# A change to a kernel

A Trainium2 kernel in Tile. Each change is traced through the code before it is run; then its result is given, and at the end why.

## The inputs

From the reference program:

~~~python
D_MODEL = 1024
BATCH = 1
SEQ = 256
DEPTH = 2
DEC_BATCH = 8
DEC_SEQ = 4
PAST_LEN = 2048
PAGE_SIZE = 128
N_EVEN = (DEPTH + 1) // 2
N_ODD = DEPTH // 2
N_SUB = 3
EPS = 1e-6
A_HEADS = 8
A_KV_HEADS = 2
A_HEAD_DIM = 64
A_GROUP = A_HEADS // A_KV_HEADS
WINDOW = 128
ROPE_THETA = 500000.0
ROT_DIM = A_HEAD_DIM // 4
B_WIDTH = D_MODEL // 2
B_BLOCKS = 8
B_BLOCK_DIM = B_WIDTH // B_BLOCKS
CONV_W = 4
RG_C = 8.0
C_HEADS = 8
C_KEY_DIM = D_MODEL // C_HEADS
C_VAL_DIM = D_MODEL // C_HEADS
C_CHUNK = 32
D_FF = ((8 * D_MODEL // 3 + 127) // 128) * 128
A_Q = A_HEADS * A_HEAD_DIM
A_KV = A_KV_HEADS * A_HEAD_DIM
EVEN_IN = A_Q + 2 * A_KV + 2 * B_WIDTH
EVEN_MIX = A_Q + B_WIDTH
C_HK = C_HEADS * C_KEY_DIM
ODD_MIX = C_HEADS * C_VAL_DIM
ODD_IN = 2 * C_HK + 2 * ODD_MIX
kernel_name = 'hybrid_swa_rglru_hgrn2_macaron_step'
~~~

The reference program's inputs, by name, type and shape:

~~~text
x_prompt: float32 [1, 256, 1024]
x_sample: float32 [8, 4, 1024]
c_prompt: float32 [1, 1024]
c_sample: float32 [8, 1024]
cache_k_win: float32 [1, 8, 128, 2, 64]
cache_v_win: float32 [1, 8, 128, 2, 64]
state_conv_rglru: float32 [1, 8, 3, 512]
state_h_rglru: float32 [1, 8, 512]
state_s_hgrn: float32 [1, 8, 8, 128, 128]
norm_pre: float32 [2, 3, 1024]
norm_post: float32 [2, 3, 1024]
ada_w: float32 [2, 3, 1024, 3072]
ada_b: float32 [2, 3, 3072]
ffn1_w_in: float32 [2, 1024, 5632]
ffn1_w_out: float32 [2, 2816, 1024]
ffn2_w_in: float32 [2, 1024, 5632]
ffn2_w_out: float32 [2, 2816, 1024]
even_w_in: float32 [1, 1024, 1792]
even_w_out: float32 [1, 1024, 1024]
attn_sinks: float32 [1, 8]
rg_conv_w: float32 [1, 4, 512]
rg_conv_b: float32 [1, 512]
rg_wa: float32 [1, 8, 64, 64]
rg_ba: float32 [1, 512]
rg_wx: float32 [1, 8, 64, 64]
rg_bx: float32 [1, 512]
rg_lambda: float32 [1, 512]
odd_w_in: float32 [1, 1024, 4096]
odd_w_out: float32 [1, 1024, 1024]
hgrn_lb_logits: float32 [2, 1024]
hgrn_gnorm: float32 [1, 128]
~~~

## The kernel

This version passes the check below. Parts that the changes do not touch are left out, as marked.

~~~python
from contextlib import ExitStack
import numpy as np
import concourse.bass as bass
import concourse.tile as tile
from concourse import mybir
from concourse._compat import with_exitstack
F32 = mybir.dt.float32
F32R = mybir.dt.float32r
I32 = mybir.dt.int32
AF = mybir.ActivationFunctionType
OP = mybir.AluOpType
AX = mybir.AxisListType
D = 1024
NT = 288
NPR = 256
NSQ = 8
TS = 4
NB = 8
FB = 22
SW = 7
PW = 316
CW = 312
X0 = 259
# ... lines 24 to 40 stand in the diff
    nc = tc.nc
# ... lines 42 to 52 stand in the diff
        while q and q[0][1] < clk["t"]:
            q.pop(0)
        i = 0
        while i < len(q) and q[i][0] < r + c:
            r = max(r, q[i][1])
            i += 1
# ... lines 59 to 71 stand in the diff
        def __getattr__(self, name):
            f = getattr(self.e, name)
            if "dma" in name:
                return f
# ... lines 76 to 82 stand in the diff
            out = kw.get("out", args[0] if args else None)
            ins = list(args[0 if "out" in kw else 1:]) + [v for q, v in kw.items() if q not in ("out", "accum_out")]
            ins = [v for v in ins if hasattr(v, "tensor")]
# ... lines 86 to 110 stand in the diff
    mp = ctx.enter_context(tc.tile_pool(name="mp", bufs=3))
    wp = ctx.enter_context(tc.tile_pool(name="wp", bufs=3))
    bp = ctx.enter_context(tc.tile_pool(name="bp", bufs=27))
    tp = ctx.enter_context(tc.tile_pool(name="tp", bufs=8))
    sp = ctx.enter_context(tc.tile_pool(name="sp", bufs=4))
    ps = ctx.enter_context(tc.tile_pool(name="ps", bufs=4, space=bass.MemoryType.PSUM))
    def flat(name, dt=F32):
        return bp.tile([128, 2 * PW], dt, tag="b", name=name)
    def dbl(name, dt=F32, w=NT):
        return flat(name, dt).rearrange("p (c t) -> p c t", c=2)[:, :, :w]
    def tmp(name, w=NT):
        return tp.tile([128, PW], F32, tag="t", name=name)[:, :w]
    def small(name, shape, tag=None, bufs=None):
        return sp.tile(shape, F32, tag=tag or "s%d" % int(np.prod(shape[1:])), name=name, bufs=bufs)
# ... lines 125 to 131 left out
    for b in range(0, NB, 4):
        SY.dma_start(x[:, b:b + 4, :], I["xT"][:, b * NT:(b + 4) * NT].rearrange("p (b t) -> p b t", b=4))
    at = 0
    def take(n):
        nonlocal at
        at += n
        return sm[:, at - n:at]
    adab = take(144)
    gpre = take(48)
    gpost = take(48)
    cw = take(16)
    cb, ba, bx, lam = take(4), take(4), take(4), take(4)
    sinkp = take(8)
    sinks = take(2)
# ... lines 146 to 157 stand in the diff
    V.memset(ones, 1.0)
    def warm(n):
        p = aux_ps("warm")[:, :128]
        for _ in range(n):
            T.matmul(p, lhsT=ones, rhs=ones, start=True, stop=True)
    warm(WARM[0])
    eps = cp.tile([128, 1], F32, name="eps")
    V.memset(eps, EPS)
    gph = cp.tile([128, 48], F32, name="gph")
    for i in range(NSUB):
        V.tensor_scalar(out=gph[:, 8 * i:8 * i + 8], in0=gpost[:, 8 * i:8 * i + 8],
                        scalar1=1.0 if i % 3 == 1 else 0.5, scalar2=None, op0=OP.mult)
    last_table = [None]
    NOSYNC = mybir.DependencyInfo(mybir.DependencyClass.NoSync, mybir.DependencyReason.DATA)
    def act(out, in_, f, **kw):
        r = A.activation(out, in_, f, **kw)
        if last_table[0] is not None:
            tc.add_manual_dep(r.ins, last_table[0], NOSYNC, reason="activation table order")
        last_table[0] = r.ins.name
        return r
    def after(r, prior):
        tc.add_manual_dep(r.ins, prior.ins.name, NOSYNC, reason="order")
# ... lines 180 to 186 stand in the diff
                return self.add(r)
            return call
        def add(self, r):
            if self.last is not None:
                after(r, self.last)
            self.last = r
            return r
    sc = cT
    act(sc, cT, AF.Silu)
    sides = []
    def dma_eta(nbytes, free=0.0):
        clk["dma"] = max(clk["dma"], clk["t"] + 1.2, free + 1.2) + nbytes / 0.36e6
        return clk["dma"] + 1.0
    def side(gen, *aps):
        sides.append([max(clk["t"], ready(*aps)), gen])
    def run_sides():
        moved = True
        while moved:
            moved = False
            for e in list(sides):
                if e[0] <= clk["t"]:
                    clk["step"] = clk["t"]
                    r = next(e[1], False)
                    if r is False:
                        sides.remove(e)
                    elif r is None:
                        e[0] = clk["step"] + 0.12
                    elif isinstance(r, float):
                        e[0] = clk["t"] + r
                    else:
# ... lines 217 to 226 stand in the diff
            split_some(1)
            ada_pace()
    def drain():
        while sides:
            run_sides()
            if sides:
                fill(min(e[0] for e in sides))
    def fill(t):
        while clk["t"] + GAP < t and ada_ready():
            ada_next()
        clk["t"] = max(clk["t"], t)
    units = []
    for i in range(NSUB):
# ... lines 240 to 249 left out
    def load_to(u):
        while len(raws) <= min(u, len(units) - 1):
            raw = wp.tile([128, 2048], F32, tag="raw", name="raw", bufs=RAW)
            SY.dma_start(raw, units[len(raws)])
            n = 2 * (len(raws) - RAW) + 1
            avail[raw.tensor.name] = dma_eta(1 << 20, ready(*splits[n]) if 0 <= n < len(splits) else 0.0)
            raws.append(raw)
# ... lines 257 to 275 left out
    def split_some(steps):
        rest[0] -= steps
        if rest[0] <= 0 and len(splits) < min(oldest[0] + HL, nhalf):
            split_to(len(splits))
            rest[0] = REST
    def mm3(out, w, o, hk, first, last):
        wh, wl = w[0][:, o:o + 128], w[1][:, o:o + 128]
        T.matmul(out, lhsT=wh, rhs=hk[:, 0, :], start=first, stop=False)
        T.matmul(out, lhsT=wh, rhs=hk[:, 1, :], start=False, stop=False)
        T.matmul(out, lhsT=wl, rhs=hk[:, 0, :], start=False, stop=last)
    def proj_in(n, hk, done, first=None):
        outer = OUTER
        early = 2 if first else outer
        ws = [get_w(False) for _ in range(early)]
        oldest[0] = wat[0] - outer if not first else 0
        rest[0] = SPARE
# ... lines 292 to 298 stand in the diff
            for j in js:
                T.matmul(pp[j], lhsT=ws[j][0][:, o:o + 128], rhs=hk[k][:, 1, :], start=False, stop=k == NB - 1)
        for k in range(NB):
            if first:
                first(k)
            if k == NB - 1 and early < outer:
                js = range(early, outer)
                ws += [get_w(False) for _ in js]
                oldest[0] = 0
                for j in js:
                    for w, h in ((0, 0), (0, 1), (1, 0)):
                        for q in range(k):
                            T.matmul(pp[j], lhsT=ws[j][w][:, 128 * q:128 * q + 128], rhs=hk[q][:, h, :],
# ... lines 312 to 326 left out
    def proj_out(nk, hk, done, late):
        for b in range(NB):
            p = aux_ps(f"y{b}")[:, :NT]
            for k in range(nk):
                o = (b * nk + k) % 8
                if o == 0:
                    w = get_w()
                    until(*w)
                if b == 0:
                    until(hk[k])
                mm3(p, w, 128 * o, hk[k], k == 0, k == nk - 1)
                if b == NB - 1 and k == nk - 3:
                    late()
                yield
            done(b, p)
    def split_x(src, hk):
        A.activation(hk[:, 0, :], src, AF.Copy)
        V.tensor_tensor(out=hk[:, 1, :], in0=src, in1=hk[:, 0, :].bitcast(F32), op=OP.subtract)
# ... lines 345 to 357 stand in the diff
            mods[i] = (mp.tile([128, 24, 9], F32, tag="mod", name=f"mod{i}", bufs=3),
                       mp.tile([128, 8, 9], F32, tag="modA", name=f"modA{i}", bufs=3),
# ... lines 360 to 365 stand in the diff
        ada_load_to(n)
# ... lines 367 to 403 stand in the diff
    def ada_plan(goal, span):
        goal = min(goal, len(chunks))
        left = goal - ada_st["n"]
        ada_st["rate"] = span / left if left > 0 else None
        ada_st["goal"] = goal
        ada_st["limit"] = goal + NCH
        ada_st["next"] = clk["t"] + (ada_st["rate"] or 0)
    def ada_pace():
        if ada_st["rate"] and clk["t"] >= ada_st["next"] and ada_st["n"] < ada_st["goal"] and ada_ready():
# ... lines 413 to 419 stand in the diff
    def table(f):
        act(small("tab", [128, 1]), eps, f)
    def seqs(a):
        return a[:, NPR:NT].rearrange("p (s t) -> p s t", t=TS)
    def seqb(m):
        return m[:, 1:9].unsqueeze(2).to_broadcast([128, NSQ, TS])
    def rsqrt(ms, n, name):
        u, w = tmp(name), tmp(name + "w")
        V.tensor_scalar(out=w, in0=ms, scalar1=1.0 / n, scalar2=EPS, op0=OP.mult, op1=OP.add)
        act(u, ms, AF.Abs_reciprocal_sqrt, bias=eps, scale=1.0 / n)
        V.tensor_tensor(out=w, in0=w, in1=u, op=OP.mult)
        V.scalar_tensor_tensor(out=w, in0=w, scalar=-0.5, in1=u, op0=OP.mult, op1=OP.mult)
        V.scalar_tensor_tensor(out=u, in0=w, scalar=1.5, in1=u, op0=OP.add, op1=OP.mult)
        return u
    def narrow(name):
        return small(name, [128, NG], tag="nr", bufs=8)
# ... lines 436 to 450 stand in the diff
        clk["xw"] = w
        if prior:
            yield 12.0
        t0 = flat("xsq")[:, :2 * NT]
        for b in range(0, NB, 2):
            t = flat("xsq")[:, :2 * NT] if b else t0
            r = A.activation(t, x[:, b:b + 2, :].rearrange("p c t -> p (c t)"), AF.Square)
            if prior:
                after(r, prior)
            if b:
                (G if prior else V).tensor_tensor(out=t0, in0=t0, in1=t, op=OP.add)
        yield
        p = aux_ps("xms")[:, :NG]
        for c in range(2):
            sums(p, t0[:, NT * c:NT * c + NT], c == 0, c == 1)
        V.tensor_scalar(out=w, in0=p, scalar1=1.0 / D, scalar2=EPS, op0=OP.mult, op1=OP.add)
    def h_tiles():
        hk = [mp.tile([128, 2, NT], F32R, tag=f"h{b}", name=f"h{b}", bufs=1) for b in range(NB)]
        return hk, tp.tile([128, NB, NSQ, TS], F32, tag="hs", name="hs", bufs=1)
# ... lines 470 to 495 left out
    def pre(i, iv, update, v, a):
        mod, mA, _ = mods[i]
        hk, hs = h_tiles()
        spans = {0: 1, 1: 1, 2: 2, 4: 2, 6: 2}
        t = {}
        for b in range(NB + 1):
# ... lines 502 to 513 left out
            if n:
                s_shift(b, n, mod, hs, v)
# ... lines 516 to 520 left out
    def pre_first():
        mod, mA, _ = mod_of(0)
        hk, hs = h_tiles()
        st = {}
        adab1 = cp.tile([128, 8], F32, name="adab1")
        V.tensor_scalar(out=adab1, in0=adab[:, 8:16], scalar1=1.0, scalar2=None, op0=OP.add)
# ... lines 527 to 553 stand in the diff
        def finish(c):
            pt = aux_ps("adaT")
            for q in range(2):
                T.matmul(pt[:, 9 * q:9 * q + 9], lhsT=st[c][:, 128 * q:128 * q + 128], rhs=fold, start=True, stop=True)
            V.tensor_scalar(out=mA[:, c, :], in0=pt[:, 9:18], scalar1=adab1[:, c:c + 1], scalar2=gpre[:, c:c + 1],
                            op0=OP.add, op1=OP.mult)
            V.tensor_scalar(out=mod[:, c, :], in0=pt[:, 0:9], scalar1=adab[:, c:c + 1], scalar2=None, op0=OP.add)
            t = h_scale(c, mA, st["iv"], V)
            h_high(hk[c], c, t, mod, A)
            s_scale(c, 1, mA, hs, V)
            s_mult(c, 1, st["iv"], hs, V)
            s_shift(c, 1, mod, hs, V)
            s_high(hk, c, hs, A)
            h_low(hk[c], c, t, mod, V)
            s_low(hk, c, hs, V)
        def before(k):
            if k == 0:
                for _ in x_stats():
                    pass
                ada(0)
# ... lines 574 to 583 stand in the diff
                finish(0)
                ada(2)
                finish(1)
            if k + 3 < NB:
                warm(WARM[3] if k else WARM[4])
                ada(k + 3)
            if k + 2 < NB:
                finish(k + 2)
            elif k == NB - 2:
                ada_st["n"] = NC0
                ada_plan(NCH + NC0, SPAN[0])
                tick = small("tick", [128, 1], tag="tick", bufs=1)
                clk["pool"] = G.tensor_copy(tick, mA[:, NB - 1, 0:1])
# ... lines 597 to 601 left out
    def out_proj(i, nk, hk):
        mG = mods[i][2]
        final = i == NSUB - 1
        yg = []
        ss = tp.tile([128, 3, NT], F32, tag="yss", name="yss", bufs=1)
        st = {}
        ns = 1 if final else 3
        dv, da, dg = Chain(V), Chain(A), Chain(G)
        def done(b, p):
            v, a = (dv, da) if b == NB - 1 else (V, A)
            ts = [ss[:, q, :] if b == 0 else tmp(f"ysq{q}") for q in range(ns)]
            a.activation(ts[0], p, AF.Square)
# ... lines 614 to 629 stand in the diff
                    e.tensor_tensor(out=ss[:, q, :], in0=ss[:, q, :], in1=ts[q], op=OP.add)
            st[b] = ts
        def late():
            if not final:
                ada_need(NCH * (i + 1) + NC0)
            st["y"] = aux_ps("yms")[:, :NG]
            acc = [ss[:, q, :] for q in range(ns)]
            sums(st["y"], acc[0], True, False)
            sums(st["y"], st[NB - 2][0], False, False)
            if not final:
                st["x"] = aux_ps("xyms")
                for t in (acc, st[NB - 2]):
# ... lines 642 to 667 stand in the diff
                SY.dma_start(O["x"][:, (b - 1) * NT:(b + 1) * NT], x[:, b - 1:b + 1, :].rearrange("p b t -> p (b t)"))
        if final:
            da.activation(ivs, iv, AF.Copy)
            for b in range(NB):
# ... lines 672 to 687 stand in the diff
            side(x_stats(da.last))
        return hk
    def ffn(hk, first=None):
        g2 = []
        st = {}
        def done(j, p):
            if j % 2 == 0:
                s = tmp("fs")
                act(s, p, AF.Silu)
                st["s"] = s
            else:
                m = st["s"]
# ... lines 700 to 708 left out
    def softplus_neg():
        n, e, z, z2, acc = [cp.tile([128, 4], F32, name=f"sp_{q}") for q in "nezqa"]
        V.tensor_scalar(out=n, in0=lam, scalar1=-1.0, scalar2=None, op0=OP.mult)
        V.tensor_tensor(out=e, in0=n, in1=lam, op=OP.max)
        act(e, e, AF.Exp, scale=-1.0)
        V.tensor_scalar(out=z, in0=e, scalar1=2.0, scalar2=None, op0=OP.add)
        V.reciprocal(z, z)
        V.tensor_tensor(out=z, in0=z, in1=e, op=OP.mult)
        V.tensor_tensor(out=z2, in0=z, in1=z, op=OP.mult)
# ... lines 718 to 721 left out
        V.tensor_tensor(out=acc, in0=acc, in1=z, op=OP.mult)
        V.tensor_scalar(out=n, in0=n, scalar1=0.0, scalar2=None, op0=OP.max)
        V.tensor_tensor(out=acc, in0=acc, in1=n, op=OP.add)
        V.tensor_scalar(out=sp8, in0=acc, scalar1=-8.0, scalar2=None, op0=OP.mult)
        V.tensor_scalar(out=sp16, in0=acc, scalar1=-16.0, scalar2=None, op0=OP.mult)
    def rope(p, dst, cos, sin, after=None):
# ... lines 728 to 731 left out
        T.matmul(pr, lhsT=rot, rhs=xs, start=True, stop=True)
        V.tensor_tensor(out=dst, in0=xs, in1=cos, op=OP.mult)
        V.tensor_tensor(out=xs, in0=pr, in1=sin, op=OP.mult)
        V.tensor_tensor(out=dst, in0=dst, in1=xs, op=OP.add)
        if after:
            after()
    def transposes(src, cols, name):
        pt = aux_ps(name)
# ... lines 740 to 743 left out
    def token_major(src, name):
        pt = transposes(src, TOK3, name)
# ... lines 746 to 753 left out
        V.scalar_tensor_tensor(out=s, in0=pss, scalar=0.125, in1=mask.unsqueeze(1).to_broadcast([128, hg, nk]),
                               op0=OP.mult, op1=OP.add)
        mx = small("mx", [128, hg])
        V.tensor_reduce(out=mx, in_=s, axis=AX.X, op=OP.max)
        V.tensor_tensor(out=mx, in0=mx, in1=sink, op=OP.max)
        V.tensor_scalar(out=mx, in0=mx, scalar1=-1.0, scalar2=None, op0=OP.mult)
# ... lines 760 to 763 left out
        V.tensor_tensor(out=es, in0=sink, in1=mx, op=OP.add)
        act(es, es, AF.Exp)
        V.tensor_tensor(out=den, in0=den, in1=es, op=OP.add)
        V.reciprocal(den, den)
        V.tensor_tensor(out=s, in0=s, in1=den.unsqueeze(2).to_broadcast([128, hg, nk]), op=OP.mult)
        return s
    def even_mixer(hk):
# ... lines 771 to 807 left out
        mix = [None] * NB
# ... lines 809 to 814 left out
        def att_prompt(n, g0, op, last):
# ... lines 816 to 827 left out
            for kv in range(2):
                r = slice(64 * kv, 64 * kv + 64)
                pt = aux_ps("pT")
# ... lines 831 to 849 left out
        def att_sample():
# ... lines 851 to 868 left out
            for kv in range(2):
                r = slice(64 * kv, 64 * kv + 64)
                pt = transposes(ss[kv][:, 0, :], TOK3, "pTs2")
# ... lines 872 to 916 left out
        def gated():
            left[0] -= 1
            if left[0]:
                return
            for u in range(2):
                act(gxd[u], gxd[u], AF.Gelu_apprx_tanh)
            table(AF.Abs_reciprocal_sqrt)
            for b in range(4):
                gx = gxd[b // 2][:, b % 2, :]
                hs = xcd[b // 2][:, b % 2, :]
                o = tmp("ob")
                V.tensor_tensor(out=o[:, :NPR], in0=gx[:, :NPR], in1=hs[:, :NPR], op=OP.mult)
                V.tensor_tensor(out=seqs(o), in0=seqs(gx), in1=groups(hs, X0 - 1)[:, :, 1:1 + TS], op=OP.mult)
                mix[b] = dbl(f"m{b}", F32R)
                split_x(o, mix[b])
# ... lines 932 to 981 left out
    oml = cp.tile([128, 8], F32, name="oml")
    def lower_bound():
        m, e0, e1 = [cp.tile([128, 8], F32, name=f"lb_{q}") for q in "mab"]
        l0, l1 = lbl[:, 0:8], lbl[:, 8:16]
        V.tensor_tensor(out=m, in0=l0, in1=l1, op=OP.max)
        V.tensor_tensor(out=e0, in0=l0, in1=m, op=OP.subtract)
        V.tensor_tensor(out=e1, in0=l1, in1=m, op=OP.subtract)
        act(e0, e0, AF.Exp)
        act(e1, e1, AF.Exp)
        V.tensor_tensor(out=m, in0=e0, in1=e1, op=OP.add)
        V.reciprocal(m, m)
        V.tensor_tensor(out=e0, in0=e0, in1=m, op=OP.mult)
        V.tensor_tensor(out=e1, in0=e1, in1=m, op=OP.mult)
# ... lines 995 to 1000 stand in the diff
        acc = dbl("acc")
        S0 = [[flat(f"S0{c}")[:, :512] for c in range(2)] for _ in range(2)]
        for a in range(2):
            for c in range(2):
                G.dma_start(S0[a][c], I["s0"][2 * p + a][:, 512 * c:512 * (c + 1)])
        yield [Kp, Qp]
        for a in range(2):
            d = aux_ps("dg")
            for i in range(2):
                c = slice(128 * i, 128 * i + 128)
                T.matmul(d[:, c], lhsT=Kp[:, a, c], rhs=Qp[:, a, c], start=True, stop=True)
            T.matmul(d[:32, 256:288], lhsT=Kp[:, a, 256:288], rhs=Qp[:, a, 256:288], start=True, stop=True)
            V.tensor_tensor(out=acc[:, a, :256].rearrange("p (i t) -> p i t", i=2),
# ... lines 1014 to 1016 left out
        V.tensor_tensor(out=Qp, in0=Qp, in1=Fp, op=OP.mult)
# ... lines 1018 to 1020 left out
        for l in range(1, 8):
            half = 1 << (l - 1)
# ... lines 1023 to 1062 left out
        for a in range(2):
            pt = aux_ps("ktp")
# ... lines 1065 to 1083 left out
        for a in range(2):
            op = aux_ps("o")
            T.matmul(op[:, 0:128], lhsT=vt[a][:, 0:128], rhs=acc[:, a, 0:128], start=True, stop=False)
            T.matmul(op[:, 128:256], lhsT=vt[a][:, 128:256], rhs=acc[:, a, 128:256], start=False, stop=False)
            T.matmul(op[:, 256:288], lhsT=vt[a][:32, 256:384], rhs=acc[:32, a, 256:288], start=False, stop=False)
            T.matmul(op[:, 256:288], lhsT=xs_[:, 128 * a:128 * a + 128], rhs=sel[:, 2:34], start=False, stop=False)
            T.matmul(op[:, 128:256], lhsT=sms[a], rhs=Qp[:, a, 128:256], start=False, stop=True)
            osq.append(tmp("osq"))
            A.activation(osq[a], op[:, :NT], AF.Square)
            ops.append(op)
        yield osq
        for a in range(2):
            no = aux_ps("oms")[:, :NT]
# ... lines 1097 to 1102 stand in the diff
            A.activation(kr[:, 128 * a:128 * a + 128].rearrange("p (j t) -> p j t", j=4),
                         Kp[:, a, NPR:].unsqueeze(1).to_broadcast([128, 4, 32]), AF.Copy)
        yield
        pk = aux_ps("krt")
        for a in range(2):
            T.transpose(pk[:, 128 * a:128 * a + 128], kr[:, 128 * a:128 * a + 128], ident)
        ks = flat("ks", F32R)[:, :256]
        A.activation(ks, pk[:, :256], AF.Copy)
        V.tensor_tensor(out=ks[64:96], in0=pk[64:96, :256], in1=ks[64:96].bitcast(F32), op=OP.subtract)
        for a in range(2):
            xp = aux_ps("xi")
            for j in range(4):
                T.matmul(xp[32 * j:32 * j + 32, :256], lhsT=Qp[:, a, NPR:], rhs=S0[a][j // 2][:, 256 * (j % 2):256 * (j % 2) + 256],
# ... lines 1116 to 1143 left out
    def v_token(p, out):
# ... lines 1145 to 1147 left out
        yield
        pt = aux_ps("vtp")
        for c in range(3):
            T.transpose(pt[:, 128 * c:128 * (c + 1)], vs[:, 128 * c:128 * (c + 1)], ident)
        t = flat("vt")[:, :384]
        A.activation(t, pt[:, :384], AF.Copy)
        out.append(t)
    def odd_mixer(hk):
        lmask = flat("lmask", I32)[:, :448].rearrange("p (l t) -> p l t", l=7)
        after(G.dma_start(lmask, I["lmask"].rearrange("p (l t) -> p l t", l=7)), clk["pool"])
        after(G.dma_start(smask2, I["smask2"].rearrange("p (l t) -> p l t", l=2)), clk["pool"])
        sel = tmp("sel", 42)
        after(G.dma_start(sel, I["sel"]), clk["pool"])
# ... lines 1161 to 1166 stand in the diff
                pr, w, a = j // 6, j % 6 // 2, j % 2
                hd = 2 * pr + a
                if w == 0:
                    if a == 0:
                        st.update(F=dbl(f"F{pr}"), K=dbl(f"K{pr}"), Q=dbl(f"Q{pr}"), v=[])
                    f, k = st["F"][:, a, :], st["K"][:, a, :]
                    act(f, p, AF.Sigmoid)
                    V.tensor_scalar(out=f, in0=f, scalar1=oml[:, hd:hd + 1], scalar2=lb[:, hd:hd + 1], op0=OP.mult, op1=OP.add)
                    G.tensor_scalar(out=k, in0=f, scalar1=-1.0, scalar2=1.0, op0=OP.mult, op1=OP.add)
                elif w == 1:
                    A.activation(st["Q"][:, a, :], p, AF.Copy)
                    if a:
                        osb.append(dbl(f"os{pr}"))
                        st["tree"] = tree(pr, st["F"], st["K"], st["Q"], st["v"], lmask, sel, osb[-1])
                        side(st["tree"])
                else:
                    side(v_token(p, st["v"]))
            else:
# ... lines 1185 to 1194 stand in the diff
        return mix
    hk = None
    for i in range(NSUB):
        first = None
        if i == 0:
            hk, first = pre_first()
# ... lines 1201 to 1203 left out
        else:
            ada_plan(NCH * (i + 1) + NC0, SPAN[i])
# ... lines 1206 to 1213 left out
        hk = out_proj(i, NB if mixer else FB, g)
def _prepare(a):
    f32 = np.float32
    def blocks(w, cols):
        k, n = w.shape
        return np.ascontiguousarray(w.reshape(k // 128, 128, n // cols, cols).transpose(2, 1, 0, 3))
    def feat(v):
        return v.reshape(-1, 128).T
    r = {}
    xs = np.concatenate([a["x_prompt"].reshape(NPR, D), a["x_sample"].reshape(NSQ * TS, D)], axis=0)
    r["xT"] = xs.T.reshape(NB, 128, NT).transpose(1, 0, 2).reshape(128, NB * NT)
    c = np.zeros((32, D), f32)
    c[0] = a["c_prompt"][0]
# ... lines 1227 to 1236 stand in the diff
    r["wf_in"] = wi.reshape(4, FB, 128, 2048)
    wo = np.stack([a[n][l] for l in range(2) for n in ("ffn1_w_out", "ffn2_w_out")])
    wo = wo.reshape(4, FB, 128, NB, 128).transpose(0, 3, 1, 2, 4).reshape(4, FB // 2, 16, 128, 128)
    r["wf_out"] = wo.transpose(0, 1, 3, 2, 4).reshape(4, FB // 2, 128, 2048)
    def units(w):
        b = blocks(w, 128)
        n = b.shape[0]
        return b.reshape(n // 2, 2, 128, -1).transpose(0, 2, 1, 3).reshape(n // 2, 128, -1)
    we = a["even_w_in"][0]
    heads = np.concatenate([np.concatenate([np.arange(64 * j, 64 * j + 64), np.arange(256 + 64 * j, 320 + 64 * j)])
                            for j in range(4)])
    order = np.concatenate([np.arange(1280, 1792), np.arange(512, 768), heads, np.arange(768, 1280)])
    r["we_in"] = units(we[:, order])
    r["we_out"] = units(a["even_w_out"][0][np.concatenate([np.arange(512, 1024), heads])])
    wo = a["odd_w_in"][0]
    cols = []
    for p in range(4):
        for o in (1024, 0, 2048):
            cols.append(np.arange(o + 256 * p, o + 256 * p + 256))
    cols.append(np.arange(3072, 4096))
    r["wo_in"] = units(wo[:, np.concatenate(cols)])
    r["wo_out"] = units(a["odd_w_out"][0])
    s = a["attn_sinks"][0]
    cols = [feat(a["ada_b"].reshape(-1)), feat(a["norm_pre"].reshape(-1)), feat(a["norm_post"].reshape(-1)),
            feat(a["rg_conv_w"].reshape(-1)), feat(a["rg_conv_b"].reshape(-1)), feat(a["rg_ba"].reshape(-1)),
# ... lines 1262 to 1268 stand in the diff
    r["conv"] = a["state_conv_rglru"][0].reshape(NSQ, 3, 4, 128).transpose(3, 2, 0, 1).reshape(128, 96)
    r["hst"] = a["state_h_rglru"][0].reshape(NSQ, 4, 128).transpose(2, 1, 0).reshape(128, 32)
    g = np.zeros((8, 128, 128), f32)
    for n, w in enumerate((a["rg_wa"][0], a["rg_wx"][0])):
        for b in range(4):
            g[4 * n + b, :64, :64] = w[2 * b]
            g[4 * n + b, 64:, 64:] = w[2 * b + 1]
    r["rgw"] = g.transpose(1, 0, 2).reshape(128, 1024)
    r["s0"] = a["state_s_hgrn"][0].transpose(1, 2, 0, 3).reshape(8, 128, 1024)
    r["ident"] = np.eye(128, dtype=f32)
    pos = np.concatenate([np.arange(NPR), np.tile(2048 + np.arange(TS), NSQ)]).astype(f32)
    inv = (f32(500000.0) ** (-np.arange(0, 16, 2, dtype=f32) / f32(16))).astype(f32)
    ang = (pos[None, :] * inv[:, None]).astype(f32)
# ... lines 1282 to 1299 left out
    def level(n, l):
        half = 1 << l
# ... lines 1302 to 1315 left out
def kernel(**inputs):
# ... lines 1317 to 1320 left out
    ins = {k: nc.dram_tensor(f"in_{k}", v.shape, mybir.dt.from_np(v.dtype), kind="ExternalInput").ap()
# ... lines 1322 to 1343 left out
    return tuple(np.ascontiguousarray(t) for t in r)
~~~

## The check

Each version is built for the chip and then run in the instruction-level simulator with its race detector on. The run must end, and the outputs must be finite and agree with the reference within bounds. A version can fail by a data race, a semaphore race, a deadlock, NaN or inf, wrong values, a read of memory that it has not written, or a refusal by the build. The simulator fills memory that was never written with NaN and refuses most reads of bytes that still belong to an earlier tile. Tile gives a tile its slot at its first write; tiles of one tag take their slots in the order in which the code first writes them, while other ready work may be reordered; a deadlock over slots is found when the kernel is built.

## Change 1, to the kernel above

~~~diff
--- before.py
+++ after.py
@@ -24,17 +24,19 @@
 EPS = 1e-6
 NEG = -1e30
 NSUB = 6
-RAW, HL, AW = 3, 5, 4
+RAW, HL, AW = 2, 5, 3
 OUTER, KO = 4, 8
 EV = 4.0
 CV = (0.5, 1.5)
 WARM = (28, 4, 4, 0, 12)
 GAP = 0.4
+KEEP = 99.0
+GAPS = (0.4, 0.4, 0.8, 0.4, 0.8)
 SPARE, REST = 5, 3
-STAGE, AHEAD = (2, 3, 5, 7), 4
-NCH, NC0 = 24, 16
+STAGE, AHEAD = (3, 6), 4
+NCH, NC0 = 12, 8
 SPAN = (190, 95, 185, 185, 170, 190)
-N_SMALL = 144 + 48 + 48 + 16 + 16 + 8 + 2 + 16 + 1 + 9
+N_SMALL = 144 + 48 + 48 + 16 + 16 + 8 + 2 + 16 + 1 + 9 + 18
 NG = NT // 4
 @with_exitstack
 def tile_trunk(ctx: ExitStack, tc: tile.TileContext, I: dict, O: dict):
@@ -42,11 +44,12 @@
     SY = nc.sync
     clk = {"t": 0.0, "dma": 0.0, "step": 0.0}
     avail = {}
+    shared = set()
     held = {"V": [], "A": [], "G": []}
     def ready(*aps):
         t = 0.0
         for ap in aps:
-            t = max(t, avail.get(ap.tensor.name, 0.0) + 0.12)
+            t = max(t, avail.get(ap.tensor.name, 0.0) + 0.2)
         return t
     def place(e, r, c):
         q = held[e]
@@ -59,13 +62,13 @@
         q.insert(i, (r, r + c))
         return r + c
     def cost(e, name, n, ins, out, kw):
+        by_ap = sum(hasattr(kw.get(q), "tensor") for q in ("scale", "bias", "scalar", "scalar1"))
         if e == "V":
-            return 0.07 + n / 960
+            return 0.07 + n / (1920 if name == "tensor_copy" else 960) + 0.06 * min(by_ap, 1)
         if e == "G":
-            return 0.15 + n / 475
+            return 0.15 + n / (950 if name == "tensor_scalar" else 475)
         src = bass.MemoryType.PSUM in str(ins[0].space) if ins else False
-        return (0.05 if src else 0.092) + n / 1200
-    LOG = __import__('builtins').__dict__.setdefault('MLOG', [])
+        return (0.05 if src else 0.092) + n / 1200 + 0.095 * min(by_ap, 1) + 0.09 * ("accum_out" in kw)
     class Timed:
         def __init__(self, e, key):
             self.e, self.key = e, key
@@ -76,7 +79,6 @@
             def call(*args, **kw):
                 r = f(*args, **kw)
                 self.note(name, args, kw)
-                LOG.append((getattr(getattr(r,'ins',r),'name','?'),self.key,self.st,avail[(kw.get('out',args[0] if args else None)).tensor.name],self.c))
                 return r
             return call
         def note(self, name, args, kw):
@@ -86,25 +88,25 @@
             k = self.key
             if k == "P":
                 n = out.free_size()
-                start = max([clk["t"]] + [avail.get(v.tensor.name, 0.0) + 0.12 for v in ins])
+                start = max([clk["t"]] + [avail.get(v.tensor.name, 0.0) + 0.2 for v in ins])
                 if name == "transpose":
-                    c = 0.11
+                    c = 0.16
                 elif "float32r" in str(ins[0].dtype):
                     c = n / 2400 + 0.003
                 elif kw["lhsT"].free_size() <= 32:
-                    c = max(n / 2400, 0.02) + 0.04
+                    c = n / 2400 + 0.016
                 else:
-                    c = max(n / 600, 0.21)
+                    c = max(n / 600, 0.098)
                 clk["t"] = end = start + c
-                self.st = start; self.c = c
             else:
                 n = max(v.free_size() for v in ins + [out])
-                r = max([clk["t"]] + [avail.get(v.tensor.name, 0.0) for v in ins + [out]])
-                self.st = r; self.c = cost(k, name, n, ins, out, kw)
-                end = place(k, r + 0.12, cost(k, name, n, ins, out, kw))
+                alone = out.tensor.name not in shared
+                r = max([clk["t"]] + [avail.get(v.tensor.name, 0.0) for v in ins + [out] * alone])
+                far = any(bass.MemoryType.PSUM in str(v.space) for v in ins)
+                end = place(k, r + (0.2 if far else 0.12), cost(k, name, n, ins, out, kw))
             for o in (out, kw.get("accum_out")):
                 if o is not None:
-                    avail[o.tensor.name] = end
+                    avail[o.tensor.name] = max(end, avail.get(o.tensor.name, 0.0)) if o.tensor.name in shared else end
             clk["step"] = max(clk["step"], end)
     V, A, G, T = Timed(nc.vector, "V"), Timed(nc.scalar, "A"), Timed(nc.gpsimd, "G"), Timed(nc.tensor, "P")
     cp = ctx.enter_context(tc.tile_pool(name="cp", bufs=1))
@@ -146,12 +148,16 @@
     lbl = take(16)
     gn = take(1)
     fold = take(9)
+    foldg = take(18)
     ident = cp.tile([128, 128], F32, name="ident")
     G.dma_start(ident, I["ident"])
-    hot = cp.tile([128, 4, 128], F32, name="hot")
+    hot = cp.tile([128, 128], F32, name="hot")
     V.memset(hot, 0.0)
     for j in range(4):
-        V.memset(hot[32 * j:32 * j + 1, j, :], 1.0)
+        V.memset(hot[32 * j:32 * j + 1, :], 1.0)
+    diag = cp.tile([128, 4, NG], F32, name="diag")
+    V.memset(diag, 0.0)
+    shared.add(diag.tensor.name)
     rot = cp.tile([128, 128], F32, name="rot")
     smask2 = cp.tile([32, 2, 16], I32, name="smask2")
     ones = cp.tile([128, 128], F32, name="ones")
@@ -180,7 +186,7 @@
         return r
     class Chain:
         def __init__(self, e):
-            self.e, self.last = e, None
+            self.e, self.key, self.last = e, e.key, None
         def __getattr__(self, name):
             def call(*args, **kw):
                 r = getattr(self.e, name)(*args, **kw)
@@ -217,10 +223,15 @@
                         e[0] = ready(*r)
                     moved = True
                     break
-    def until(*aps):
-        while ready(*aps) > clk["t"] + GAP and ada_ready():
-            ada_next()
-            run_sides()
+    def until(*aps, gap=GAP, step=None):
+        while ready(*aps) > clk["t"] + gap and (step or ada_ready()):
+            if ada_ready():
+                (step or ada_next)()
+                run_sides()
+            elif ready(*aps) > clk["t"] + KEEP:
+                warm(1)
+            else:
+                break
     def drive(main):
         for _ in main:
             run_sides()
@@ -292,7 +303,7 @@
         pp = [aux_ps(f"pj{j}")[:, :NT] for j in range(outer)]
         def group(js, k):
             o = 128 * k
-            until(hk[k])
+            until(hk[k], gap=GAP if k else GAPS[4], step=ada_half)
             for j in js:
                 T.matmul(pp[j], lhsT=ws[j][0][:, o:o + 128], rhs=hk[k][:, 0, :], start=k == 0, stop=False)
                 T.matmul(pp[j], lhsT=ws[j][1][:, o:o + 128], rhs=hk[k][:, 0, :], start=False, stop=False)
@@ -345,13 +356,13 @@
     mods = {}
     chunks = [(i, c) for i in range(NSUB) for c in range(NCH)]
     aw = []
-    ada_st = {"n": 0, "acc": None, "rate": None, "next": 0.0, "limit": 0}
+    ada_st = {"n": 0, "acc": None, "rate": None, "next": 0.0, "limit": 0, "half": None}
     def ada_load_to(n):
         while len(aw) <= min(n, len(chunks) - 1):
             i, c = chunks[len(aw)]
-            w = wp.tile([128, 1024], F32, tag="aw", name=f"aw{i}_{c}", bufs=AW)
+            w = wp.tile([128, 2048], F32, tag="aw", name=f"aw{i}_{c}", bufs=AW)
             SY.dma_start(w, I["w_ada"][i, c])
-            avail[w.tensor.name] = t = dma_eta(1 << 19)
+            avail[w.tensor.name] = t = dma_eta(1 << 20)
             aw.append((w, t))
     def mod_of(i):
         if i not in mods:
@@ -360,6 +371,8 @@
                        mp.tile([128, 8, 9], F32, tag="modG", name=f"modG{i}", bufs=3))
         return mods[i]
     def ada_ready():
+        if ada_st["half"]:
+            return True
         n = ada_st["n"]
         if n >= len(chunks) or n >= ada_st["limit"]:
             return False
@@ -367,37 +380,61 @@
         return aw[n][1] <= clk["t"]
     def ada_finish(i, g, acc):
         mod, mA, mG = mod_of(i)
-        nb = 2 if g else 4
-        asb = flat("asb")
-        A.activation(asb[:, :128 * nb], acc[:, :128 * nb], AF.Copy)
+        asb = flat("asb")[:, :512]
+        A.activation(asb, acc, AF.Copy)
         yield [asb]
         pt = aux_ps("adaT")
-        for b in range(nb):
-            T.transpose(pt[:, 128 * b:128 * (b + 1)], asb[:, 128 * b:128 * (b + 1)], ident)
-        o = 16 * g
+        o, nj = (16, 2) if g else (0, 4)
+        for b in range(4):
+            if g:
+                T.matmul(pt[:, 18 * b:18 * b + 18], lhsT=asb[:, 128 * b:128 * b + 128], rhs=foldg, start=True, stop=True)
+            else:
+                T.transpose(pt[:, 128 * b:128 * (b + 1)], asb[:, 128 * b:128 * (b + 1)], ident)
+        m = 9 if g else 32
         V.tensor_tensor(
-            out=mod[:, o:o + 4 * nb, :].rearrange("p (j b) m -> p b j m", b=nb),
-            in0=pt[:, :128 * nb].rearrange("p (b j m) -> p b j m", b=nb, j=4)[:, :, :, 0:9],
-            in1=adab[:, 24 * i + o:24 * i + o + 4 * nb].rearrange("p (j b) -> p b j", b=nb).unsqueeze(3)
-            .to_broadcast([128, nb, 4, 9]),
+            out=mod[:, o:o + 4 * nj, :].rearrange("p (j b) m -> p b j m", b=4),
+            in0=pt[:, :4 * nj * m].rearrange("p (b j m) -> p b j m", b=4, j=nj)[:, :, :, 0:9],
+            in1=adab[:, 24 * i + o:24 * i + o + 4 * nj].rearrange("p (j b) -> p b j", b=4).unsqueeze(3)
+            .to_broadcast([128, 4, nj, 9]),
             op=OP.add)
         V.scalar_tensor_tensor(out=mG if g else mA, in0=mod[:, 8 + 8 * g:16 + 8 * g, :], scalar=1.0,
                                in1=(gph if g else gpre)[:, 8 * i:8 * i + 8].unsqueeze(2).to_broadcast([128, 8, 9]),
                                op0=OP.add, op1=OP.mult)
     def ada_next():
+        if ada_st["half"]:
+            ada_rest()
+        else:
+            for _ in ada_steps(1):
+                pass
+    def ada_half():
+        if ada_st["half"]:
+            ada_rest()
+        else:
+            ada_st["half"] = ada_steps(2)
+            next(ada_st["half"])
+    def ada_rest():
+        for _ in ada_st["half"]:
+            pass
+        ada_st["half"] = None
+    def ada_steps(parts):
         n = ada_st["n"]
         ada_st["n"] += 1
         i, c = chunks[n]
         ada_load_to(n)
         g = int(c >= NC0)
-        k, o = (c - NC0, 0) if g else (c // 2, 256 * (c % 2))
         if c in (0, NC0):
             ada_st["acc"] = aux_ps(f"ada{i}{g}")
         acc = ada_st["acc"]
         w = aw[n][0]
-        for j in range(4):
-            T.matmul(acc[32 * j:32 * j + 32, o:o + 256], lhsT=sc[:, k, :], rhs=w[:, 256 * j:256 * j + 256],
-                     start=c in (0, NC0), stop=c in (NC0 - 1, NCH - 1))
+        m = 512 // parts
+        for q in range(parts):
+            if q:
+                yield
+            for j in range(4):
+                k = 2 * (c - NC0) + j // 2 if g else c
+                T.matmul(acc[32 * j:32 * j + 32, m * q:m * q + m], lhsT=sc[:, k, :],
+                         rhs=w[:, 512 * j + m * q:512 * j + m * q + m],
+                         start=c in (0, NC0) and q == 0, stop=c in (NC0 - 1, NCH - 1) and q == parts - 1)
         ada_load_to(n + AW)
         if c in (NC0 - 1, NCH - 1):
             side(ada_finish(i, g, acc))
@@ -413,7 +450,7 @@
             ada_next()
             ada_st["next"] += ada_st["rate"]
     def ada_need(n):
-        while ada_st["n"] < n:
+        while ada_st["n"] < n or ada_st["half"]:
             ada_next()
             run_sides()
         drain()
@@ -436,15 +473,33 @@
     def sums(out, t, first, last):
         for j in range(4):
             T.matmul(out[32 * j:32 * j + 32, :], lhsT=ones[:, :32], rhs=t[:, NG * j:NG * j + NG], start=first, stop=last)
-    def newton(u, w, v=V):
+    def to_diag(u, j, e):
+        q = slice(32 * j, 32 * j + 32)
+        if e.key == "A":
+            return e.activation(diag[q, j, :], u[q, :], AF.Copy)
+        return e.tensor_copy(diag[q, j, :], u[q, :])
+    def newton(u, w, v, a=None, n=1):
         t = narrow("nt")
-        v.tensor_tensor(out=t, in0=w, in1=u, op=OP.mult)
-        v.scalar_tensor_tensor(out=t, in0=t, scalar=-0.5, in1=u, op0=OP.mult, op1=OP.mult)
+        if n == 1:
+            v.tensor_tensor(out=t, in0=w, in1=u, op=OP.mult)
+        else:
+            v.scalar_tensor_tensor(out=t, in0=w, scalar=n * EPS, in1=u, op0=OP.add, op1=OP.mult)
+        if a:
+            to_diag(u, 0, v)
+            to_diag(u, 1, v)
+            to_diag(u, 2, a)
+            to_diag(u, 3, a)
+        v.scalar_tensor_tensor(out=t, in0=t, scalar=-0.5 / n, in1=u, op0=OP.mult, op1=OP.mult)
+        if a:
+            r = tmp("rt").rearrange("p (j t) -> p j t", j=4)
+            v.scalar_tensor_tensor(out=r, in0=t.unsqueeze(1).to_broadcast([128, 4, NG]), scalar=1.5, in1=diag,
+                                   op0=OP.add, op1=OP.mult)
+            return r
         v.scalar_tensor_tensor(out=u, in0=t, scalar=1.5, in1=u, op0=OP.add, op1=OP.mult)
-    def spread(u, name):
+    def spread(r, name, gap):
+        until(r, gap=gap, step=ada_half)
         p = aux_ps(name)[:, :NT]
-        for j in range(4):
-            T.matmul(p[:, NG * j:NG * j + NG], lhsT=hot[:, j, :], rhs=u, start=True, stop=True)
+        T.matmul(p, lhsT=hot, rhs=r.rearrange("p j t -> p (j t)"), start=True, stop=True)
         return p
     def x_stats(prior=None):
         w = small("xw", [128, NG], tag="xw", bufs=2)
@@ -527,27 +582,19 @@
         blocks = {}
         def ada_block(c):
             for b in range(len(blocks), min(c, NB - 1) + 1):
-                src = I["w_ada"][0, 2 * b:2 * b + 2].rearrange("t p n -> p t n")
-                if b in STAGE:
-                    w = wp.tile([128, 2048], F32, tag="raw", name=f"awf{b}", bufs=RAW)
-                    SY.dma_start(w.rearrange("p (t n) -> p t n", t=2), src)
-                    blocks[b] = [w[:, :1024], w[:, 1024:]]
-                else:
-                    blocks[b] = []
-                    for t in range(2):
-                        w = wp.tile([128, 1024], F32, tag="aw", name=f"awf{b}_{t}", bufs=AW)
-                        SY.dma_start(w, src[:, t, :])
-                        blocks[b].append(w)
-                clk["dma"] += 3.0
+                tag, bufs = ("raw", RAW) if b in STAGE else ("aw", AW)
+                blocks[b] = wp.tile([128, 2048], F32, tag=tag, name=f"awf{b}", bufs=bufs)
+                SY.dma_start(blocks[b], I["w_ada"][0, b])
+                avail[blocks[b].tensor.name] = dma_eta(1 << 20)
         def ada(c):
             acc = aux_ps(f"adaf{c}")[:, :256]
             for k in range(NB):
                 j = k % 4
-                T.matmul(acc[32 * j:32 * j + 32, :], lhsT=sc[:, k, :], rhs=blocks[c][k // 4][:, 256 * j:256 * j + 256],
+                T.matmul(acc[32 * j:32 * j + 32, :], lhsT=sc[:, k, :], rhs=blocks[c][:, 256 * k:256 * k + 256],
                          start=k < 4, stop=k >= 4)
             ada_block(c + AHEAD)
             if c + AHEAD >= NB - 1:
-                load_to(min(c + AHEAD - NB + 2, RAW - 1))
+                load_to(min(c + AHEAD - NB + 2, RAW))
             asb = tmp("asf", 256)
             A.activation(asb, acc, AF.Copy)
             st[c] = asb
@@ -574,10 +621,10 @@
                 warm(WARM[1])
                 u = narrow("xiv")
                 act(u, clk["xw"], AF.Abs_reciprocal_sqrt)
-                newton(u, clk["xw"])
+                r = newton(u, clk["xw"], V, A)
                 ada(1)
                 iv = tp.tile([128, NT], F32, tag="ivs", name="ivf", bufs=1)
-                A.activation(iv, spread(u, "xivb"), AF.Copy)
+                A.activation(iv, spread(r, "xivb", GAP), AF.Copy)
                 st["iv"] = iv
                 table(AF.Silu)
                 warm(WARM[2])
@@ -614,16 +661,24 @@
             if b % 2 == 0:
                 yg.append(mp.tile([128, 2, NT], F32, tag=f"h{4 + b // 2}", name=f"yg{b}", bufs=1))
             y = yg[b // 2][:, b % 2, :]
-            a.activation(y[:, :NPR], p[:, :NPR], AF.Copy, scale=mG[:, b, 0:1])
-            v.tensor_tensor(out=seqs(y), in0=seqs(p), in1=seqb(mG[:, b, :]), op=OP.mult)
-            def cross():
+            pp, g = p[:, :NPR], mG[:, b, 0:1]
+            def prompt():
+                a.activation(y[:, :NPR], pp, AF.Copy, scale=g)
+            if b < NB - 1 or final:
+                prompt()
+                v.tensor_tensor(out=seqs(y), in0=seqs(p), in1=seqb(mG[:, b, :]), op=OP.mult)
                 if not final:
                     v.tensor_tensor(out=ts[1], in0=x[:, b, :], in1=y, op=OP.mult)
                     a.activation(ts[2], y, AF.Square)
-            if b == NB - 1:
-                st["cross"] = cross
             else:
-                cross()
+                def square():
+                    a.activation(ts[2][:, :NPR], pp, AF.Square, scale=g)
+                st["square"], st["prompt"] = square, prompt
+                v.scalar_tensor_tensor(out=ts[1][:, :NPR], in0=pp, scalar=g, in1=x[:, b, :NPR], op0=OP.mult, op1=OP.mult)
+                v.tensor_tensor(out=seqs(y), in0=seqs(p), in1=seqb(mG[:, b, :]), op=OP.mult)
+                ys = y[:, NPR:]
+                v.tensor_tensor(out=ts[1][:, NPR:], in0=x[:, b, NPR:], in1=ys, op=OP.mult)
+                v.tensor_tensor(out=ts[2][:, NPR:], in0=ys, in1=ys, op=OP.mult)
             if 0 < b < NB - 2:
                 for q in range(ns):
                     e = V if q == 1 else G
@@ -642,26 +697,34 @@
                     for q in (1, 2):
                         sums(st["x"][:, NG * (q - 1):NG * q], t[q], t is acc and q == 1, False)
         drive(proj_out(nk, hk, done, late))
-        until(st[NB - 1][0])
+        until(st[NB - 1][0], gap=GAPS[0], step=ada_half)
         sums(st["y"], st[NB - 1][0], False, True)
-        w, u = narrow("yw"), narrow("yiv")
-        dv.tensor_scalar(out=w, in0=st["y"], scalar1=1.0 / D, scalar2=EPS, op0=OP.mult, op1=OP.add)
+        u = narrow("yiv")
         da.add(act(u, st["y"], AF.Abs_reciprocal_sqrt, bias=eps, scale=1.0 / D))
-        st["cross"]()
-        newton(u, w, dv)
         if not final:
-            until(st[NB - 1][1], st[NB - 1][2])
+            st["square"]()
+            st["prompt"]()
+        if final:
+            r = newton(u, st["y"], dv, da, D)
+        else:
+            newton(u, st["y"], dv, None, D)
+            to_diag(u, 2, da)
+            to_diag(u, 3, da)
+        if not final:
+            until(st[NB - 1][1], gap=GAPS[1], step=ada_half)
             sums(st["x"][:, 0:NG], st[NB - 1][1], False, False)
+            until(st[NB - 1][2], gap=GAPS[1], step=ada_half)
             sums(st["x"][:, NG:2 * NG], st[NB - 1][2], False, True)
-        until(u)
-        iv = spread(u, "yivb")
         ivs = tp.tile([128, NT], F32, tag="ivs", name="yivs", bufs=1)
         ivx = None
+        if final:
+            iv = spread(r, "yivb", GAPS[2])
         pool = (1, 3, 5, 7) if final else (1, 2, 3, 4, 5, 6, 7)
         def update(b):
             y = yg[b // 2][:, b % 2, :]
             e = dg if b in pool else dv
-            e.tensor_tensor(out=y, in0=y, in1=ivs if b in pool else iv, op=OP.mult)
+            if b or final:
+                e.tensor_tensor(out=y, in0=y, in1=ivs if b in pool else iv, op=OP.mult)
             e = dg if not final and b not in (0, 2, 3) else dv
             e.tensor_tensor(out=x[:, b, :], in0=x[:, b, :], in1=y, op=OP.add)
             if final and b % 2:
@@ -672,16 +735,20 @@
                 update(b)
             return None
         r = narrow("xv")
+        to_diag(u, 0, dv)
         dv.scalar_tensor_tensor(out=r, in0=st["x"][:, NG:2 * NG], scalar=1.0 / D, in1=u, op0=OP.mult, op1=OP.mult)
+        to_diag(u, 1, dv)
         dv.scalar_tensor_tensor(out=r, in0=st["x"][:, 0:NG], scalar=2.0 / D, in1=r, op0=OP.mult, op1=OP.add)
         dv.tensor_tensor(out=r, in0=r, in1=u, op=OP.mult)
         dv.tensor_tensor(out=r, in0=r, in1=clk["xw"], op=OP.add)
         ux = narrow("xiv")
         da.add(act(ux, r, AF.Abs_reciprocal_sqrt))
+        iv = spread(diag, "yivb", GAPS[2])
+        y = yg[0][:, 0, :]
+        dv.tensor_tensor(out=y, in0=y, in1=iv, op=OP.mult)
+        r = newton(ux, r, dv, da)
         da.activation(ivs, iv, AF.Copy)
-        newton(ux, r, dv)
-        until(ux)
-        ivx = spread(ux, "xivb")
+        ivx = spread(r, "xivb", GAPS[3])
         hk = pre(i + 1, ivx, update, dv, da)
         clk["prior"] = (da.last, dv.last)
         if i < NSUB - 2:
@@ -995,6 +1062,7 @@
         V.tensor_tensor(out=lb, in0=e0, in1=e1, op=OP.add)
         V.tensor_tensor(out=lb, in0=lb, in1=e0, op=OP.subtract)
         V.tensor_scalar(out=oml, in0=lb, scalar1=-1.0, scalar2=1.0, op0=OP.mult, op1=OP.add)
+    ended = set()
     def halves(t, n, half):
         return t[:, :, :n].rearrange("p a (n c h) -> p a n c h", c=2, h=half)
     def tree(p, Fp, Kp, Qp, vt, lmask, sel, osb):
@@ -1097,6 +1165,7 @@
             T.matmul(no, lhsT=ones, rhs=osq[a], start=True, stop=True)
             iv = rsqrt(no, 128, "oiv")
             V.scalar_tensor_tensor(out=osb[:, a, :], in0=ops[a][:, :NT], scalar=gn, in1=iv, op0=OP.mult, op1=OP.mult)
+        ended.add(p)
     def tree_states(p, Kp, Qp, S0, T2, vt, xs_):
         kr = flat("kr")
         for a in range(2):
@@ -1161,6 +1230,7 @@
         sel_of[0] = sel
         osb = []
         mix = []
+        ended.clear()
         st = {}
         def done(j, p):
             if j < 24:
@@ -1185,10 +1255,16 @@
                 q = j - 24
                 g = tmp("gs")
                 act(g, p, AF.Silu)
-                o = osb[q // 2][:, q % 2, :]
-                V.tensor_tensor(out=o, in0=o, in1=g, op=OP.mult)
                 mix.append(dbl(f"o{q}", F32R))
-                split_x(o, mix[-1])
+                gate = gated(q, g, mix[q])
+                if next(gate, None):
+                    side(gate)
+        def gated(q, g, out):
+            while q // 2 not in ended:
+                yield 1.0
+            o = osb[q // 2][:, q % 2, :]
+            V.tensor_tensor(out=o, in0=o, in1=g, op=OP.mult)
+            split_x(o, out)
         drive(proj_in(32, hk, done))
         drain()
         table(AF.Abs_reciprocal_sqrt)
@@ -1227,10 +1303,9 @@
     c[1:9] = a["c_sample"]
     r["cT"] = c.T.reshape(NB, 128, 32).transpose(1, 0, 2).reshape(128, NB * 32)
     wa = a["ada_w"].reshape(NSUB, NB, 128, 3 * D)
-    w0 = wa[..., :2 * D].reshape(NSUB, NB, 128, 4, 2, 256).transpose(0, 1, 4, 2, 3, 5).reshape(NSUB, NC0, 128, D)
-    w_ada = np.concatenate([w0, wa[..., 2 * D:]], axis=1)
-    wf = wa[0][..., :2 * D].reshape(2, 4, 128, 2, NB, 128).transpose(4, 0, 2, 1, 3, 5)
-    w_ada[0, :NC0] = wf.reshape(NC0, 128, D)
+    wg = wa[..., 2 * D:].reshape(NSUB, 4, 2, 128, D).transpose(0, 1, 3, 2, 4).reshape(NSUB, 4, 128, 2 * D)
+    w_ada = np.concatenate([wa[..., :2 * D], wg], axis=1)
+    w_ada[0, :NB] = wa[0][..., :2 * D].reshape(NB, 128, 2, NB, 128).transpose(3, 1, 0, 2, 4).reshape(NB, 128, 2 * D)
     r["w_ada"] = w_ada
     wi = np.stack([a[n][l] for l in range(2) for n in ("ffn1_w_in", "ffn2_w_in")])
     wi = wi.reshape(4, NB, 128, 2, FB, 128).transpose(0, 4, 2, 3, 1, 5)
@@ -1262,7 +1337,8 @@
             feat(a["rg_bx"].reshape(-1)), feat(a["rg_lambda"].reshape(-1)), np.broadcast_to(s, (128, 8)),
             np.broadcast_to(s.reshape(2, 1, 4, 1), (2, NSQ, 4, TS)).reshape(2, 128).T,
             feat(a["hgrn_lb_logits"].reshape(-1)), feat(a["hgrn_gnorm"].reshape(-1)),
-            (np.arange(128)[:, None] % 32 == np.arange(9)[None, :]).astype(f32)]
+            (np.arange(128)[:, None] % 32 == np.arange(9)[None, :]).astype(f32),
+            (np.arange(128)[:, None] % 64 == np.concatenate([np.arange(9), np.arange(32, 41)])[None, :]).astype(f32)]
     r["small"] = np.concatenate(cols, axis=1)
     r["kc"] = a["cache_k_win"][0].transpose(2, 3, 0, 1).reshape(128, NSQ * 128)
     r["vc"] = a["cache_v_win"][0].transpose(1, 0, 2, 3).reshape(128, NSQ * 128)
~~~

### Trace

1. The hunks in order.
- Constants: RAW 3→2, AW 4→3, STAGE, NCH/NC0 24/16→12/8, N_SMALL +18.
- `ready`, `cost`, `note`: trace-time clock figures, a `shared` set, LOG removed.
- `foldg` is added, `hot` becomes [128,128], and `diag` [128,4,72] is zeroed.
- `Chain` gains `key`; `until` gains `gap` and `step`.
- The ada tiles become [128,2048]; `ada_finish` is rewritten; `ada_steps` can stop half-way.
- `to_diag`, `newton` and `spread` move from four matmuls to one.
- `pre_first` stages whole blocks over tags `aw` and `raw`.
- `out_proj` reorders the tail for b=7 and folds EPS in differently.
- `ended` and `gated` are added in the odd mixer, and `_prepare` gets new layouts.

2. Space. `raw` loses 8192 bytes a partition. `aw` goes from 4×4096 to 3×8192, +8192. `hot` is -1536, `diag` is +1152, `small` is +72. The net is -312 bytes, so there is no growth.

3. Do host and device agree on w_ada? Non-gate chunks are `wa[..., :2*D]`, (6,8,128,2048), and gate chunks `wg` are (6,4,128,2048). Together they make 12 = NCH. For c<8 the device uses k=c and columns 512j, so quadrant j holds outputs 512j..512j+511. After the transpose, block b column 32j+m is feature block 4j+b. The view `(b j m)` has 4·4·32=512 columns, and `mod[0:16]` as `(j b)` matches.

4. Gate chunks: k=2(c-8)+j//2, and column 512j of w is input half j//2, output half j%2. Quadrants 0 and 2 must be added, and likewise 1 and 3. `foldg` has ones where p%64 is 0..8 and 32..40, which does exactly that. The output is 18 columns per b, so 4·2·9=72, and `mod[16:24]` receives block 4j+b. `take(18)` follows `take(9)`, and the new array is last in `cols`. This closes.

5. Submodule 0: the host transpose (3,1,0,2,4) gives column 256k+128t+n for block c. The device reads `256*k:256*k+256`, quadrant k%4, with start for k<4. `fold` sums p%32, and q=0 is shift and q=1 scale, as `finish` uses them. Gate chunks 8..11 of submodule 0 keep the common layout.

6. Does splitting one chunk into halves damage the accumulation? For c=0, q=0 start is true on each quadrant. For q=1 start is false into columns 256:512. The Trainium skill's PSUM page says a first matmul clears the bits of the whole bank in its quadrants, and a later one overwrites where the bit is clear. So columns 256:512 are overwritten at c=0 and accumulated at c=1. If c=0 runs unsplit, one 512-column matmul sets every bit. Mixed splitting of later chunks adds to the same columns. 512 fp32 fill one bank exactly. `A.activation(asb, acc)` reads 128×512, all written, since four 32-row outputs cover the partitions.

7. Can a half be forgotten? `ada_ready` returns true while `half` is set, `ada_next` then runs `ada_rest`, and `ada_need` loops `or ada_st["half"]`. The stop and the `ada_finish` side come after the second half. `ada_load_to(n + AW)` also comes after it, so tile n+3 claims slot n only behind all reads in code order.

8. The staging rings. aw order: blocks 0,1,2,4,5,7. Block 4 is loaded after `ada(0)`, 5 after `ada(1)`, 7 after `ada(3)`, each with an already-read predecessor. raw order: unit 0, blocks 3 and 6, then the later units. In `ada(3)`, block 7 is issued before `load_to(1)`. Unit 1 takes block 3's slot. Unit 1 waits for block 3's reader `ada(3)`, but `ada(3)` needs nothing behind that DMA on the sync queue. `ada(4)` asks for `load_to(2)`, and unit 2 waits for the slot of block 6 or of unit 1. The body of `get_w` and the initial `ada_block` call are left out, so the early load of unit 0 is not in the print. The printed lines show no cycle.

9. The spread. `hot` has ones in rows 0, 32, 64, 96 in all columns. `sums` writes equal values on the 32 rows of each quadrant j. `to_diag` puts u[32j:32j+32] into `diag[.., j, :]` only, everything else staying 0.0 from the memset. The matmul gives column 72j+t the value u[32j,t]. In `newton` with `a`, r=(t+1.5)·diag, zero off the diagonal as t is finite on all rows. 4·72=288 fits `tmp`. Every later writer touches the same diagonal blocks, so zeros persist.

10. With n=1024: t=(y+1024·EPS)·u, then ·(-0.5/1024)·u, equal to -0.5(y/D+EPS)u². The non-final call refines u in place before all four `to_diag` calls. `spread(diag)` is emitted before `newton(ux, ...)` overwrites `diag`, so the write-after-read edge is in the right direction and Tile tracks it. `shared` affects only clock estimates. `y` is the only PSUM input of the scalar_tensor_tensor.

11. Tail for b=7. `ts[1]` gets (p·g)·x for 0:256 and x·ys for 256:288. `ts[2]` gets the square with scale g, then ys². All columns are written before `sums`. `square` and `prompt` are called after the y statistics and before `update`. The closures bind that call's own `pp`, `g`, `ts`. Bank y7 is held longer, beside yms, xyms, an ada accumulator and adaT, about five banks. `proj_in` already keeps four plus an accumulator.

12. Is block 0 multiplied twice or never? `dv.tensor_tensor(y, y, iv)` does it once for non-final, and `if b or final` skips it in `update(0)`. Blocks 1..7 use `ivs`, written before `pre`. In the final case `r` and `iv` exist before `ivs` is copied.

13. The odd mixer: `next(gate, None)` gives 1.0 if the tree has not ended, and then a side resumes it, the float branch setting the time. Otherwise the gate completes and returns None. `mix[q]` is unwritten until then, but `drain()` precedes `return mix`. `ended.clear()` precedes the trees. Could held `gs` tiles exhaust tag t's 8 slots? `sel` takes one, `osq` two, `rsqrt` two at a time, leaving about three. The tree of pair 3 starts at j=21, while its gates begin at j=30, so one or two held `gs` fit. More would need a late tree 2, which the printed clock does not indicate.

14. The `until` loop: with `step` set and ada not ready it either warms (needs a 99 wait) or breaks, so it ends. During `pre_first`, `limit` is 0, so no ada chunk starts early. `v.space` and `key` exist on what they are called on.

15. The riskiest new access is the single matmul over `diag`, written by two engines in parts. It closes by the memset zeros, the disjoint quadrant writes and the emission order in step 10. The remaining doubt is slot order in `raw` and in tag `t`, where part of the code is left out. The forecast is a pass.

Verdict before the run: it passes the check (chance of passing: 77 in 100).

### Result

The version passed the check.

## Why change 1 passed

A near version read memory that it had not written, or went out of bounds:

~~~text
RuntimeError: Attempt to read data for sbuf tensor os3_10847 (id: 1312) accessed memory that's potentially conflicting with
  - Q0_9640 (line 120, id: 1162)
  - acc_10533 (line 120, id: 1279)
~~~

From that version to this one:

~~~diff
--- before.py
+++ after.py
@@ -1063,4 +1063,5 @@
         V.tensor_tensor(out=lb, in0=lb, in1=e0, op=OP.subtract)
         V.tensor_scalar(out=oml, in0=lb, scalar1=-1.0, scalar2=1.0, op0=OP.mult, op1=OP.add)
+    ended = set()
     def halves(t, n, half):
         return t[:, :, :n].rearrange("p a (n c h) -> p a n c h", c=2, h=half)
@@ -1165,4 +1166,5 @@
             iv = rsqrt(no, 128, "oiv")
             V.scalar_tensor_tensor(out=osb[:, a, :], in0=ops[a][:, :NT], scalar=gn, in1=iv, op0=OP.mult, op1=OP.mult)
+        ended.add(p)
     def tree_states(p, Kp, Qp, S0, T2, vt, xs_):
         kr = flat("kr")
@@ -1229,4 +1231,5 @@
         osb = []
         mix = []
+        ended.clear()
         st = {}
         def done(j, p):
@@ -1253,8 +1256,14 @@
                 g = tmp("gs")
                 act(g, p, AF.Silu)
-                o = osb[q // 2][:, q % 2, :]
-                V.tensor_tensor(out=o, in0=o, in1=g, op=OP.mult)
                 mix.append(dbl(f"o{q}", F32R))
-                split_x(o, mix[-1])
+                gate = gated(q, g, mix[q])
+                if next(gate, None):
+                    side(gate)
+        def gated(q, g, out):
+            while q // 2 not in ended:
+                yield 1.0
+            o = osb[q // 2][:, q % 2, :]
+            V.tensor_tensor(out=o, in0=o, in1=g, op=OP.mult)
+            split_x(o, out)
         drive(proj_in(32, hk, done))
         drain()
~~~

The fragile place is the read of `osb[q // 2]` in the odd mixer. `tree` is a side generator, and its last step writes `osb[:, a, :]`. The step at which it resumes depends on the modelled clock `clk["t"]`, which this change recalibrates. Tile orders a read only behind writes already emitted. A gate emitted first therefore reads a tile with no write behind it.

The near version multiplied directly in `done`: `o = osb[q // 2][:, q % 2, :]`. Its message names `os3`, the output of pair 3, as overlapping `Q0` and an `acc`, both older tiles of the `bp` ring. That is a read before the tree's write. That the tree was still suspended is likely, since the message does not name the pair of instructions.

The passing version closes it in code: `while q // 2 not in ended: yield 1.0` holds the read, `ended.add(p)` comes after both halves are written, `ended.clear()` comes before the trees are made, and `drain()` finishes held gates before `return mix`.

The kernel before the change had the direct read too. Only its schedule protected it, likely because tree 3 ended before the gates at j = 30 and 31. The deciding rule comes from the code and the message.

On a chip. No chip run of this version is shown, and a pass in the simulator leaves that open.

The trace in hindsight. Step 13 decided it in part: it followed `gated`, `ended` and `drain()`, but asked only about completeness and held slots. It never stated that a direct multiply could read `os3` before its write, and step 15 ranked `diag` as riskiest instead. The space sum recounts to -8192 + 8192 - 1536 + 1152 + 72 = -312, and pair 3 does start its tree at j = 21 and its gates at j = 30.

Step 8 rested on the left-out `get_w` and initial `ada_block` call. Step 13's "one or two held `gs` fit" and step 11's "about five banks" were estimates. The pass settles for this build that no slot cycle arises in `raw` or tag `t`.

To carry over. When a change retunes an emission-time clock that decides when side generators resume, check that every tile a generator writes has its write emitted before each reader, by an explicit flag rather than by the modelled times.
